# A change to a kernel

A Trainium2 kernel in raw Bass. Each change is traced through the code before it is run; then its result is given, and at the end why.

## The inputs

From the reference program:

~~~python
D_MODEL = 1024
BATCH = 1
SEQ = 512
DEPTH = 2
D_MIX = D_MODEL
LRU_WIDTH = D_MIX // 4
LRU_BLOCKS = 4
LRU_BLOCK_W = LRU_WIDTH // LRU_BLOCKS
CONV_WIDTH = 4
LRU_C = 8.0
MLA_HEADS = 6
MLA_NOPE = 64
MLA_ROPE = 32
MLA_V = 64
MLA_Q_RANK = 192
MLA_KV_RANK = 128
NSA_HEADS = 6
NSA_KV_HEADS = 2
NSA_GROUP = NSA_HEADS // NSA_KV_HEADS
NSA_HEAD_DIM = 64
NSA_KV = NSA_KV_HEADS * NSA_HEAD_DIM
CMP_LEN = 32
CMP_STRIDE = 16
CMP_HIDDEN = 128
SEL_LEN = 64
SEL_TOPK = 16
WINDOW = 512
FORCE_BONUS = 1.0e3
Q_BLOCK = 128
D_FF = 2816
N_EXPERTS = 8
TOP_K = 2
D_FF_EXPERT = 1408
N_DENSE = (DEPTH + 1) // 2
N_MOE = DEPTH // 2
ROPE_THETA = 10000.0
EPS = 1e-6
NEG_INF = -1.0e30
IN_SPLITS = (LRU_WIDTH, LRU_WIDTH,
             MLA_Q_RANK, MLA_KV_RANK, MLA_ROPE,
             NSA_HEADS * NSA_HEAD_DIM, NSA_KV, NSA_KV, NSA_KV, NSA_KV, NSA_KV, NSA_KV, 3 * NSA_HEADS)
IN_COLS = sum(IN_SPLITS)
kernel_name = 'hymba_style_lru_mla_nsa_moe_block'
~~~

The reference program's inputs, by name, type and shape:

~~~text
x: float32 [1, 512, 1024]
norm_mix: float32 [2, 1024]
w_in: float32 [2, 1024, 2034]
lru_conv_w: float32 [2, 4, 256]
lru_conv_b: float32 [2, 256]
lru_wa: float32 [2, 4, 64, 64]
lru_ba: float32 [2, 256]
lru_wx: float32 [2, 4, 64, 64]
lru_bx: float32 [2, 256]
lru_lambda: float32 [2, 256]
mla_q_norm: float32 [2, 192]
mla_w_uq: float32 [2, 192, 576]
mla_kv_norm: float32 [2, 128]
mla_w_ukv: float32 [2, 128, 768]
nsa_cmp_pos: float32 [2, 2, 32, 64]
nsa_cmp_w1: float32 [2, 2, 2048, 128]
nsa_cmp_w2: float32 [2, 2, 128, 64]
nsa_gate_b: float32 [2, 18]
w_out: float32 [2, 1024, 1024]
norm_ffn: float32 [2, 1024]
ffn_w_gate: float32 [1, 1024, 2816]
ffn_w_up: float32 [1, 1024, 2816]
ffn_w_down: float32 [1, 2816, 1024]
router_w: float32 [1, 1024, 8]
moe_w_gate: float32 [1, 8, 1024, 1408]
moe_w_up: float32 [1, 8, 1024, 1408]
moe_w_down: float32 [1, 8, 1408, 1024]
norm_final: float32 [1024]
~~~

## The kernel

This version passes the check below. Parts that the changes do not touch are left out, as marked.

~~~python
from contextlib import ExitStack
import concourse.bass as bass
from concourse import mybir
ALU = mybir.AluOpType
ACT = mybir.ActivationFunctionType
F32 = mybir.dt.float32
BF16 = mybir.dt.bfloat16
F16 = mybir.dt.float16
I32 = mybir.dt.int32
AX_X = mybir.AxisListType.X
P = 128
T = 512
TT = T // P
DM = 1024
KC = DM // P
DEPTH = 2
# ... lines 17 to 21 left out
NOPE, ROPE, HD = 64, 32, 64
# ... lines 23 to 30 left out
FE = 1408
# ... lines 32 to 48 left out
NF = len(FEAT)
# ... lines 50 to 69 left out
NW = NF + KC
GELU_ROOT = 0.7978845608028654
TANH_DUO, FINISH_DUO = 12, 14
WS, WR = 2, 3
# ... lines 74 to 80 left out
NPP = _at
# ... lines 82 to 87 left out
ITEMS = 2 * TT
# ... lines 89 to 95 left out
def trunk(nc, io, known):
    with ExitStack() as ctx:
# ... lines 98 to 106 left out
        def signal(family, *item, by=1):
            raised[family] = raised.get(family, 0) + by
            raised_to[(family,) + item] = raised[family]
            return sem_of(family), by
        def ready(family, *item):
            return sem_of(family), known[(family,) + item] if known else 1
# ... lines 113 to 119 left out
        ident = sb("ident", P)
        identb = sb("identb", P // 2)[:, :].bitcast(BF16)
        identh = sb("identh", P // 2)[:, :].bitcast(F16)
        lower = sb("lower", P)
        rot64 = sb("rot64", P)
        rot32 = sb("rot32", ROPE)
        ones = sb("ones", P)
        causal = sb("causal", T)
# ... lines 128 to 132 left out
        eps = sb("eps", 1)
        trig = sb("trig", 4 * T)
        cos64, sin64, cos32, sin32 = (trig[:, i * T:(i + 1) * T] for i in range(4))
        pp = sb("pp", DEPTH * NPP)
# ... lines 137 to 148 left out
        wring_hi, wring_lo = (v[:, :].bitcast(F16).rearrange("p (s k m) -> p s k m", s=WR, k=KC)
# ... lines 150 to 211 left out
        sq = room(2 * T).rearrange("p (s t) -> p s t", s=2)
        rms, rstd = room(T), room(T)
        early, early_sq = tmp[:, 2, :], tmp[:, 3, :]
# ... lines 215 to 271 left out
        bank = [ctx.enter_context(nc.psum_tensor(f"bank{i}", [P, T], F32)) for i in range(8)]
        RING = 8
# ... lines 274 to 276 left out
        ring_of = {}
        last_reader = {}
        dense_sems = ("gate_mm", "up_mm", "silu", "product", "act_ready", "down_mm", "y_added", "hi_ready", "lo_ready",
# ... lines 280 to 283 left out
        moe_sems = ("hi_ready", "lo_ready", "up_mm", "down_mm", "silu", "product", "act_ready", "y_out", "turned_mm",
# ... lines 285 to 293 left out
        def par(l, name, i=0, n=1):
            a = l * NPP + PC[name] + i
            return pp[:, a:a + n]
        def roped_tensor(name, c):
            return {"q": qn[:, c, :], "kc": kcT, "ks": ksT, "kw": kwT, "kpe": kpe[NOPE:DQK, :]}[name]
        def feat_index(name, c):
            return [(f[0], f[1]) for f in FEAT].index((name, c))
        still = identb.unsqueeze(1).broadcast_to([P, TT, P])
        def spare(pe, n, b, w, x):
# ... lines 303 to 311 stand in the diff
                for f in range(FC):
                    slot = f % GS
                    pe.wait_ge(D["lo_ready"], e * FC + f + 1)
                    pe.wait_ge(D["product"], e * FC + FC + last_in(2, f) + 1)
                    def gate_or_up(g, k):
                        return product(bank[2 * (f % 2) + g][:, :], gu_hi[:, slot, g, k, :], gu_lo[:, slot, g, k, :],
                                       hh[:, k, :], hl[:, k, :], k == 0, k == KC - 1)
                    if f == 0:
                        for k in range(KC):
                            pe.wait_ge(*ready("hl", 0, "ffn", k))
                            gate_mm = gate_or_up(0, k)
                            if k == KC - 1:
                                gate_mm.then_inc(D["gate_mm"], 1)
                            up_mm = gate_or_up(1, k)
                        up_mm.then_inc(D["up_mm"], 1)
                    else:
                        for k in range(KC):
                            gate_mm = gate_or_up(0, k)
                        gate_mm.then_inc(D["gate_mm"], 1)
                        for k in range(KC):
                            up_mm = gate_or_up(1, k)
                        up_mm.then_inc(D["up_mm"], 1)
                pe.wait_ge(D["wd_lo_ready"], e * FC + 2 * FC)
                pe.wait_ge(D["y_added"], e * KC + KC - 4 + 1)
                spare(pe, 8, bank[4], wd_hi[:, 0, 0:P], wd_hi[:, 0, 0:T])
                pe.wait_ge(D["act_ready"], e * FC + FC)
                for m in range(KC):
                    pe.wait_ge(D["y_added"], e * KC + KC + m - 4 + 1)
                    for f in range(FC):
                        mm = product(bank[4 + m % 4][:, :], wd_hi[:, f, m * P:(m + 1) * P],
                                     wd_lo[:, f, m * P:(m + 1) * P], act_hi[:, f, :], act_lo[:, f, :],
# ... lines 343 to 352 stand in the diff
                for i in range(TT):
                    t = slice(i * P, (i + 1) * P)
                    out = b[:, i * NE:(i + 1) * NE]
                    pe.matmul(out, hh[:, k, t], wrt_hi[:, k, :], start=(k == 0 and i == 0), stop=False,
                              skip_group_check=True)
                    pe.matmul(out, hh[:, k, t], wrt_lo[:, k, :], start=False, stop=False, skip_group_check=True)
                    mm = pe.matmul(out, hl[:, k, t], wrt_hi[:, k, :], start=False, stop=(k == KC - 1),
                                   skip_group_check=True)
                if k == KC - 1:
                    mm.then_inc(*signal("router_mm"))
                for i in range(TT):
                    ring_of[("tok_h", i)] = 4 + i
                    mm = pe.transpose(bank[4 + i][:, :].bitcast(BF16)[:, k * P:(k + 1) * P],
                                      hh[:, k, i * P:(i + 1) * P], identb)
                    if k == KC - 1:
                        mm.then_inc(*signal("tok_h_mm", i))
                if k < KC - 1:
                    spare(pe, 3, beside, identb, still)
            def turn_half(src, family, unit, dtype):
                for i in range(TT):
                    b = take((family, i), (family, i), 4)[:, :].bitcast(dtype)
                    for k in range(KC):
                        mm = pe.transpose(b[:, k * P:(k + 1) * P], src[:, k, i * P:(i + 1) * P], unit)
                    mm.then_inc(*signal(family + "_mm", i))
            b = take(("count",), ("places",), 4)
            spare(pe, 9, b, identb, still)
            pe.wait_ge(*ready("sel"))
            pe.wait_ge(*ready("counters"))
            for j in range(TT):
                mm = pe.matmul(b[:, TT * NE:(TT + 1) * NE], onesb, selb[:, j, :], start=(j == 0), stop=(j == TT - 1))
            for i in range(TT):
                for j in range(i + 1):
                    mm = pe.matmul(b[:, i * NE:(i + 1) * NE], lowerb if j == i else onesb, selb[:, j, :],
                                   start=(j == 0), stop=(j == i))
            mm.then_inc(*signal("count_mm"))
            turn_half(hl, "tok_l", identh, F16)
# ... lines 389 to 422 left out
        def experts_pe(pe, product):
# ... lines 424 to 476 left out
            def up_stream(G):
# ... lines 478 to 481 left out
                pe.wait_ge(M["product"], FC + G - 1)
# ... lines 483 to 531 left out
            with pe.If(over > 0):
                pe.wait_ge(M["gathered"], NE * KC)
                pe.wait_ge(M["product"], FC + NG)
                pe.wait_ge(M["turned"], TURNED[NE])
                pe.wait_ge(M["turned_last"], 1)
                with pe.Fori(1, ROUNDS) as r:
                    with pe.Fori(0, NE) as e:
# ... lines 539 to 549 left out
                        for f in range(FC):
                            pe.wait_ge(M["lo_ready"], n * FC + FC + f + 1)
                            pe.wait_ge(M["product"], n * FC + FC + last_in(2, f) + 1)
# ... lines 553 to 557 left out
                        pe.wait_ge(M["product"], n * FC + 2 * FC)
# ... lines 559 to 570 left out
        def experts_act(act):
# ... lines 572 to 579 left out
            def result(j, cap):
                out, src = results_part(j, cap)
                act.activation(out, src, ACT.Copy, scale=1.0 / (SW * SX)).then_inc(M["y_out"], 1)
            def turned(j, b, cap, by):
                out, src = turned_part(j, b, cap)
                act.copy(out, src).then_inc(M["turned"], by)
# ... lines 586 to 602 left out
            for G in range(NG):
                n, f = divmod(G, FC)
                act.wait_ge(M["up_mm"], G + 1)
                if G >= 2:
                    act.wait_ge(M["product"], FC + G - 1)
# ... lines 608 to 646 left out
            with act.If(over > 0):
                act.wait_ge(M["down_mm"], FC + NG)
                act.wait_ge(M["stored_last"], STORED[NE] - STORED[NE - 1])
                with act.Fori(1, ROUNDS) as r:
                    with act.Fori(0, NE) as e:
# ... lines 652 to 661 left out
                        for f in range(FC):
                            act.wait_ge(M["up_mm"], n * FC + f + 1)
                            act.wait_ge(M["product"], n * FC + FC + last_in(2, f) + 1)
# ... lines 665 to 679 left out
        def experts_dve(dve, places):
# ... lines 681 to 697 left out
            def split_product(b, two, three, cap, n_product, n_split):
                dve.scalar_tensor_tensor(out=eaf[:, two, 0:cap], in0=b[:, cap:2 * cap], scalar=1.0 / SW,
                                         in1=esg[:, two, 0:cap], op0=ALU.mult, op1=ALU.mult).then_inc(M["product"], 1)
                dve.wait_ge(M["product"], n_product)
# ... lines 702 to 794 left out
        def _(pe):
            place = [0]
            def take(job, reader, banks=RING):
                at = place[0] % banks
                place[0] = at + 1
                if at in last_reader:
                    pe.wait_ge(*ready(*last_reader[at]))
                last_reader[at] = reader
                ring_of[job] = at
                return bank[at]
            def emptied(*banks):
                for at in banks:
                    pe.wait_ge(*ready(*last_reader[at]))
            def norm_sum(tag, chunks, rows):
                b = take(("ssq",) + tag, ("rms",) + tag)
                for k in range(chunks):
                    pe.wait_ge(*ready("sq", *tag, k))
# ... lines 812 to 823 stand in the diff
                return pe.matmul(out, w_lo, x_hi, start=False, stop=last)
            pe.sem_inc(D["up_mm"], FC)
            pe.sem_inc(D["down_mm"], KC)
            pe.sem_inc(M["down_mm"], FC)
            pe.wait_ge(*ready("first_consts"))
            for l in range(DEPTH):
                place[0] = 1
# ... lines 831 to 847 stand in the diff
                            name, c, rows, p0 = FEAT[j]
                            J = NW * l + j
                            mm = product(pair[j][p0:p0 + rows, :], wring_hi[:, J % WR, k, 0:rows],
                                         wring_lo[:, J % WR, k, 0:rows], hh[:, k, :], hl[:, k, :], k == 0, k == KC - 1)
                            if k == KC - 1:
                                mm.then_inc(*signal("w_used", J))
                def hidden_beside(step, which):
# ... lines 855 to 857 left out
                    b = take(("hid", l, s), ("hid", l, s))
# ... lines 859 to 866 left out
                def feat(j):
# ... lines 868 to 872 left out
                    b = take(("feat", l, j), ("feat", l, j))
                    J = NW * l + j
                    pe.wait_ge(*ready("w_lo", J))
                    hidden = hidden_beside("feat", j)
                    for k in range(KC):
                        for _ in zip(range(LP // KC), hidden):
                            pass
                        mm = product(b[p0:p0 + rows, :], wring_hi[:, J % WR, k, 0:rows],
                                     wring_lo[:, J % WR, k, 0:rows], hh[:, k, :], hl[:, k, :], k == 0, k == KC - 1)
                    mm.then_inc(*signal("w_used", J))
                def tok(i):
                    if i == 0:
                        pe.wait_ge(*ready("wtok_lo", l))
                    b = take(("tok", l, i), ("tok", l, i))
                    t = slice(i * P, (i + 1) * P)
                    hidden = hidden_beside("tok", i)
                    for k in range(KC):
                        for _ in zip(range(LP // KC), hidden):
                            pass
                        mm = product(b[:, 0:TOKW], hh[:, k, t], hl[:, k, t], wtok_hi[:, k, :], wtok_lo[:, k, :],
                                     k == 0, k == KC - 1)
                    mm.then_inc(*signal("tok_mm", l, i))
                def rope_turn(which):
                    name, c = which
                    src = roped_tensor(name, c)
# ... lines 898 to 900 left out
                    b = take(("rot", l, name, c), ("roped", l, name, c))
                    pe.wait_ge(*(ready("kpe_up", l) if name == "kpe" else ready("feat", l, feat_index(name, c))))
                    if name == "kpe":
                        mm = pe.matmul(b[NOPE:DQK, :], rot32[NOPE:DQK, :], src, start=True, stop=True)
                    else:
                        mm = pe.matmul(b[:, :], rot64[:, :], src, start=True, stop=True)
# ... lines 907 to 909 left out
                def uq(h):
# ... lines 911 to 913 left out
                    b = take(("uq", l, h), ("qrope", l, h))
# ... lines 915 to 999 left out
                def turn(g):
                    u, i = divmod(g, TT)
                    if 0 < g < TT:
                        spare(pe, 2, out_bank[0], identb, still)
                    for ab in range(2):
# ... lines 1005 to 1010 left out
                        for kb in range(i + 1):
                            at = kb if ab == 0 else i - kb
                            mm = pe.transpose(turn_bank[n % 2][:, at * P:(at + 1) * P],
                                              Pt[u % 2][:, ab, OFF[i] + kb * P:OFF[i] + (kb + 1) * P],
                                              ident[:, :])
                        mm.then_inc(*signal("pt_mm", l, n))
                def values(u, kb):
# ... lines 1018 to 1020 left out
                    if opens and kb == 0:
# ... lines 1022 to 1024 left out
                        if before is not None:
                            pe.wait_ge(*ready("mix", l, before))
# ... lines 1027 to 1055 left out
                for m in range(KC):
                    J = NW * l + NF + m
                    b = take(("out", l, m), ("x_mixed", l, m))
                    pe.wait_ge(*ready("w_lo", J))
                    if m == 0:
                        spare(pe, 7, b, wring_hi[:, J % WR, 0, :], wring_hi[:, J % WR, 0:4, :])
                        pe.wait_ge(*ready("mix", l, 4))
                        pe.wait_ge(*ready("lru_out", l, LC - 1))
                    for k in range(KC):
                        mm = product(b[:, :], wring_hi[:, J % WR, k, :], wring_lo[:, J % WR, k, :], mixh[:, k, :],
                                     mixl[:, k, :], k == 0, k == KC - 1)
# ... lines 1067 to 1075 stand in the diff
        def _(act):
            norms = []
            def squares(tag, parts):
                for k, (src, r, wait) in enumerate(parts):
                    if wait is not None:
                        act.wait_ge(*wait)
                    if k >= 2:
                        act.wait_ge(*ready("ssq", *tag, k - 2))
                    act.activation(sq[0:r, k % 2, :], src, ACT.Square).then_inc(*signal("sq", *tag, k))
            def root(tag, parts, width):
                act.wait_ge(*ready("ssq", *tag, parts - 1))
# ... lines 1087 to 1093 stand in the diff
                root(tag, len(parts), width)
            def halves(tag):
                for k in range(KC):
                    act.wait_ge(*ready("hf", *tag, k))
                    act.activation(hh[:, k, :], hf[:, k % 2, :], ACT.Copy,
                                   scale=SX).then_inc(*signal("hh", *tag, k))
            def w_hi(J):
                act.wait_ge(*ready(f"wstage{J % WS}", J))
                if J >= WR:
                    act.wait_ge(*ready("w_used", J - WR))
                act.activation(wring_hi[:, J % WR, :, :], wstage[:, J % WS, :, :], ACT.Copy,
# ... lines 1105 to 1113 left out
            def dense_half(e, ahead):
                for f in range(FC):
                    act.wait_ge(D["gate_mm"], e * FC + f + 1)
                    act.wait_ge(D["product"], e * FC + FC + last_in(2, f) + 1)
                    act.activation(sg[:, f % 2, :], bank[2 * (f % 2)][:, :], ACT.Silu,
                                   scale=1.0 / (SW * SX)).then_inc(D["silu"], 1)
                    if f + LEAD < FC:
                        gu_hi_part(e, f + LEAD)
                        wd_hi_part(e, f + LEAD)
                    elif ahead:
                        gu_hi_part(e + 1, f + LEAD - FC)
            for name, dst in (("eps", eps), ("ones", ones), ("pp", pp)):
                act.dma_start(dst[:, :], io[name]).then_inc(*signal("first_consts", by=16))
            act.wait_ge(*ready("first_consts"))
            for l in range(DEPTH):
                if l > 0:
                    for J in range(NW * l, NW * l + WS):
                        w_hi(J)
                act.activation(rms[:, 0:1], eps[:, 0:1], ACT.Sqrt)
                if l == 0:
                    for k in range(KC):
# ... lines 1135 to 1138 left out
                        act.activation(first_sq(k), xT[:, k, :], ACT.Square).then_inc(*signal("sq", l, "mix", k))
                    for J in range(WS):
                        w_hi(J)
                else:
                    squares((l, "mix"), [(xT[:, KC - 1, :], P, x_ready(l, 0))])
                root((l, "mix"), 1, DM)
                halves((l, "mix"))
                for J in range(NW * l + WS, NW * l + WR):
# ... lines 1147 to 1150 left out
                def feat(j):
                    name, c, rows, p0 = FEAT[j]
                    act.wait_ge(*ready("w_used", NW * l + j))
                    b = bank[ring_of[("feat", l, j)]]
# ... lines 1155 to 1161 left out
                    if j < NF - 1:
                        w_hi(NW * l + j + WR)
# ... lines 1164 to 1169 left out
                def tok(i):
                    act.wait_ge(*ready("tok_mm", l, i))
                    act.activation(vtok[:, i, :], bank[ring_of[("tok", l, i)]][:, 0:TOKW], ACT.Copy,
                                   scale=1.0 / (SW * SX)).then_inc(*signal("tok", l, i))
                def latent_squares(which):
# ... lines 1175 to 1177 left out
                    else:
                        act.wait_ge(*ready("feat", l, feat_index("kvdn", 0)))
                        act.wait_ge(*ready("ssq", l, "q", 0))
# ... lines 1181 to 1183 left out
                def uq(h):
                    act.wait_ge(*ready("uq_mm", l, h))
                    act.activation(qh[0:DQK, h, :], bank[ring_of[("uq", l, h)]][0:DQK, :], ACT.Copy,
                                   scale=SCALE_MLA).then_inc(*signal("uq", l, h))
                def uk(j):
                    act.wait_ge(*ready("uk_mm", l, j))
                    b = bank[ring_of[("uk", l, j)]]
# ... lines 1191 to 1193 left out
                def uv(i):
# ... lines 1195 to 1197 left out
                    act.copy(vm[:, i, :], bank[ring_of[("uv", l, i)]][:, 0:HEADS * HD]).then_inc(*signal("uv", l, i))
# ... lines 1199 to 1218 left out
                def lru_gates(c):
# ... lines 1220 to 1222 left out
                    act.activation(sq[:, c, :], bank[ring_of[("lru", l, c, 0)]][:, :], ACT.Sigmoid,
                                   bias=par(l, "ba", c)).then_inc(*signal("lru", l, c, 0))
                    act.wait_ge(*ready("lru_mm", l, c, 1))
                    act.activation([rms, rstd][c], bank[ring_of[("lru", l, c, 1)]][:, :], ACT.Sigmoid,
                                   bias=par(l, "bx", c)).then_inc(*signal("lru", l, c, 1))
# ... lines 1228 to 1238 left out
                def lru_root(_):
                    for c in range(LC):
                        act.wait_ge(*ready("lru_step", "square", l, c))
                        act.activation(tmp[:, 2 + c, :], tmp[:, 2 + c, :],
                                       ACT.Sqrt).then_inc(*signal("lru_root", l, c))
                def turn_cmp(_):
                    for h in range(HEADS):
                        act.wait_ge(*ready("pct_mm", l, h))
                        act.copy(PTc[0:NCMP, h, :],
                                 bank[ring_of[("pct", l, h)]][0:NCMP, :]).then_inc(*signal("pct", l, h))
# ... lines 1249 to 1256 left out
                def exps(g):
# ... lines 1258 to 1261 left out
                    for ab in range(2):
                        n, N, at = 2 * g + ab, (i + 1) * P, 2 * i + ab
                        act.wait_ge(*ready("nmx", l, n))
                        act.activation(Pt[u % 2][:, ab, OFF[i]:OFF[i] + N], score_bank[n % 4][:, 0:N], ACT.Exp,
                                       bias=nmx[:, n % 8:n % 8 + 1], scale=-1.0,
                                       accum_out=ssum[:, u % 2, at:at + 1]).then_inc(*signal("p", l, n))
# ... lines 1268 to 1277 left out
                for g in range(ND + 3):
                    if g < ND:
                        exps(g)
                    if g == 2:
                        w_hi(NW * l + NF - 1 + WR)
# ... lines 1283 to 1286 left out
                for m in range(WR, KC):
                    w_hi(NW * l + NF + m)
# ... lines 1289 to 1295 left out
                act.activation(rms[:, 0:1], eps[:, 0:1], ACT.Sqrt)
                norm_rms((l, "ffn"), [(xT[:, KC - 1, :], P, ready("x_mixed", l, KC - 1))], DM)
                halves((l, "ffn"))
# ... lines 1299 to 1308 left out
                else:
                    for family, tok_, dtype in (("tok_h", tok_h, BF16), ("tok_l", tok_l, F16)):
                        for i in range(TT):
                            act.wait_ge(*ready(family + "_mm", i))
                            act.copy(tok_[:, i, :], bank[ring_of[(family, i)]][:, :].bitcast(dtype)
                                     ).then_inc(*signal(family, i))
                    experts_act(act)
            act.activation(rms_row[:, 0:1], eps[:, 0:1], ACT.Sqrt)
            for i in range(TT):
# ... lines 1318 to 1321 left out
                act.activation(rms_row[:, i:i + 1], total[:, i:i + 1], ACT.Sqrt, bias=eps[:, 0:1],
# ... lines 1323 to 1328 left out
        def _(dve):
            chained = sem("dve_chained")
            chain = [0]
            def link(ins):
                chain[0] += 1
                ins.then_inc(chained, 1)
# ... lines 1335 to 1346 stand in the diff
                if name == "hf":
                    lower_half(tag, KC - 1)
            def lower_half(tag, k):
                dve.wait_ge(*ready("hh", *tag, k))
                dve.scalar_tensor_tensor(out=hl[:, k, :], in0=hf[:, k % 2, :], scalar=SX, in1=hh[:, k, :],
                                         op0=ALU.mult, op1=ALU.subtract).then_inc(*signal("hl", *tag, k))
            def w_remainder(J):
                dve.wait_ge(*ready("w_hi", J))
                dve.scalar_tensor_tensor(out=wring_lo[:, J % WR, :, :], in0=wstage[:, J % WS, :, :], scalar=SW,
                                         in1=wring_hi[:, J % WR, :, :], op0=ALU.mult,
                                         op1=ALU.subtract).then_inc(*signal("w_lo", J))
            def keep(chunk, src, label):
                link(dve.tensor_scalar(mixh[:, chunk, :], src, SX, None, ALU.mult))
                dve.scalar_tensor_tensor(out=mixl[:, chunk, :], in0=src, scalar=SX, in1=mixh[:, chunk, :],
                                         op0=ALU.mult, op1=ALU.subtract).then_inc(*signal(*label))
            def rope(dst, src, rotated, cos, sin, a, b, label):
                link(dve.tensor_tensor(a, src, cos, ALU.mult))
                link(dve.tensor_tensor(b, rotated, sin, ALU.mult))
                if dst.shape != a.shape:
                    a, b = (v.unsqueeze(1).broadcast_to(list(dst.shape)) for v in (a, b))
                dve.tensor_tensor(dst, a, b, ALU.add).then_inc(*signal(*label))
# ... lines 1368 to 1378 left out
            def dense_half(e, ahead):
                for f in range(FC):
# ... lines 1381 to 1384 left out
                    dve.scalar_tensor_tensor(out=af[:, f % 2, :], in0=bank[2 * (f % 2) + 1][:, :],
                                             scalar=1.0 / SW, in1=sg[:, f % 2, :], op0=ALU.mult,
                                             op1=ALU.mult).then_inc(D["product"], 1)
                    dve.wait_ge(D["product"], e * FC + FC + f + 1)
# ... lines 1389 to 1398 left out
                for m in range(KC):
                    if not ahead and m >= KC - WS:
                        w_remainder(NW + m - (KC - WS))
# ... lines 1402 to 1405 left out
            dve.sem_inc(D["product"], FC)
            dve.sem_inc(D["y_added"], KC)
            dve.sem_inc(D["wd_lo_ready"], FC)
            dve.sem_inc(M["product"], FC)
            dve.sem_inc(M["lo_ready"], FC)
            dve.wait_ge(*ready("first_consts"))
            for l in range(DEPTH):
                if l == 0:
                    for k in range(1, KC):
                        dve.wait_ge(*ready("sq", l, "mix", k))
                        if k >= 2:
                            dve.wait_ge(*ready("summed", k - 1))
                        dve.tensor_tensor(early, first_sq(0) if k == 1 else early, first_sq(k),
# ... lines 1419 to 1470 left out
                def rope_step(which):
                    name, c = which
                    src = roped_tensor(name, c)
# ... lines 1474 to 1538 left out
                def cmp_probs(_):
# ... lines 1540 to 1549 left out
                    dve.reciprocal(ginv, gates).then_inc(*signal("ginv", l))
# ... lines 1551 to 1588 left out
                def scale(g):
# ... lines 1590 to 1600 left out
                    dve.reciprocal(r, r).then_inc(*signal("scale", l, g))
                    dve.wait_ge(*ready("scale", l, g))
                def scaled(n):
                    u, at = divmod(n, ITEMS)
# ... lines 1605 to 1629 left out
                for m in range(KC):
                    dve.wait_ge(*ready("w_used", NW * l + NF + m))
# ... lines 1632 to 1655 left out
                else:
# ... lines 1657 to 1675 left out
                    b = bank[ring_of[("count",)]]
# ... lines 1677 to 1680 left out
                    link(dve.tensor_tensor(cmp3, rank.unsqueeze(1).broadcast_to(square),
                                           rank.unsqueeze(2).broadcast_to(square), ALU.is_gt))
                    link(dve.tensor_reduce(rank, cmp3, AX_X, ALU.add))
                    link(dve.tensor_tensor(perm, rank.unsqueeze(1).broadcast_to(square),
                                           index.unsqueeze(2).broadcast_to(square), ALU.is_equal))
                    link(dve.tensor_tensor(cmp3, perm, index.unsqueeze(1).broadcast_to(square), ALU.mult))
                    link(dve.tensor_reduce(load, cmp3, AX_X, ALU.add))
                    dve.tensor_copy(order[:, :], load).then_inc(*signal("order"))
                    def by_rank(out, of_expert):
                        link(dve.tensor_tensor(cmp1, of_expert.unsqueeze(2).broadcast_to(full),
                                               perm.unsqueeze(1).broadcast_to(full), ALU.mult))
# ... lines 1692 to 1697 left out
                    def places():
# ... lines 1699 to 1701 left out
                        link(dve.reciprocal(rsm, rsm))
                        link(dve.tensor_tensor(lg, gate, rsm.unsqueeze(2).broadcast_to([P, TT, NE]), ALU.mult))
# ... lines 1704 to 1712 left out
                        for which, at, out in ((key_first, 0, gate_first), (key_second, TT, gate_second)):
                            link(dve.tensor_tensor(pick, key, which.unsqueeze(2).broadcast_to([P, TT, NE]), ALU.is_equal))
                            link(dve.tensor_tensor(pick, pick, gate, ALU.mult))
                            link(dve.tensor_reduce(out, pick, AX_X, ALU.add))
                            dve.tensor_scalar(row_index[:, at:at + TT], which, -1.0, None,
                                              ALU.add).then_inc(*signal("rows"))
                        link(dve.tensor_tensor(cmp3, count.unsqueeze(1).broadcast_to(square), perm, ALU.mult))
# ... lines 1720 to 1730 left out
            for i in range(TT + 1):
# ... lines 1732 to 1736 left out
                if i >= 1:
# ... lines 1738 to 1740 left out
                    if i == 1:
                        dve.reciprocal(rstd_row[:, 0:1], rms_row[:, 0:1]).then_inc(*signal("row_rstd"))
                        continue
                    link(dve.reciprocal(rstd_row[:, i - 1:i], rms_row[:, i - 1:i]))
                    dve.wait_ge(*ready("second_added", i - 1))
                    dve.scalar_tensor_tensor(out=first_row[i - 1], in0=second_row[i - 1], scalar=rstd_row[:, i - 1:i],
                                             in1=gfin, op0=ALU.mult, op1=ALU.mult).then_inc(*signal("out", i - 1))
        @block.gpsimd
        def _(pool):
            pool.wait_ge(*ready("consts"))
            pool.tensor_copy(identb, ident[:, :]).then_inc(*signal("by_pool", "unit"))
            pool.tensor_copy(identh, ident[:, :]).then_inc(*signal("by_pool", "unit"))
            pool.memset(iota[:, :], 0.0).then_inc(*signal("by_pool", "zeros"))
            pool.wait_ge(*ready("by_pool", "zeros"))
            def early_squares(tag, wait):
                for k in range(KC - 1):
                    pool.wait_ge(*wait(k))
                    if k == 0:
                        pool.tensor_tensor(early, xT[:, k, :], xT[:, k, :], ALU.mult).then_inc(*signal("early", *tag, k))
                        continue
                    if k >= 2:
                        pool.wait_ge(*ready("early", *tag, k - 1))
                    pool.tensor_tensor(early_sq, xT[:, k, :], xT[:, k, :], ALU.mult).then_inc(*signal("early_sq", *tag, k))
                    pool.wait_ge(*ready("early_sq", *tag, k))
                    pool.wait_ge(*ready("early", *tag, k - 1))
                    pool.tensor_tensor(early, early, early_sq, ALU.add).then_inc(*signal("early", *tag, k))
            for l in range(DEPTH):
                if l > 0:
                    early_squares((l, "mix"), lambda k: (D["y_added"], KC * HALVES + k + 1))
                for s, src in enumerate((kcT, vcT)):
# ... lines 1771 to 1775 left out
                    for g in range(2):
                        rows = src[g * HD:(g + 1) * HD, :]
# ... lines 1778 to 1788 left out
                if l == 0:
                    pool.wait_ge(*ready("nmx", l, 0))
                    blank = results_dram.rearrange("(p a) d -> p (a d)", p=P).rearrange("p (a n) -> p a n", n=256)
                    for a in range(0, blank.shape[1], 16):
                        n = min(16, blank.shape[1] - a)
                        pool.dma_start(blank[:, a:a + n, :], iota[:, 0:256].unsqueeze(1).broadcast_to([P, n, 256])
                                       ).then_inc(*signal("blank", by=16))
                pool.wait_ge(*ready("lru_out", l, LC - 1))
                early_squares((l, "ffn"), lambda k: ready("x_mixed", l, k))
                if l == 1:
                    pool.wait_ge(*ready("late_consts"))
                    pool.tensor_copy(lowerb, lower[:, :]).then_inc(*signal("counters"))
                    pool.tensor_copy(onesb, ones[:, :]).then_inc(*signal("counters"))
# ... lines 1802 to 1816 left out
        def _(sp):
            for k in range(0, KC, 2):
                sp.dma_start(xT[:, k:k + 2, :], io["x"][:, k * T:(k + 2) * T].rearrange("p (k t) -> p k t", k=2)
                             ).then_inc(*signal(f"x_loaded{k // 2}", by=16))
            def chunk(J):
                if J >= WS:
                    sp.wait_ge(*ready("w_lo", J - WS))
                sp.dma_start(wstage[:, J % WS, :, :], io["w_chunk"][J]).then_inc(*signal(f"wstage{J % WS}", J, by=16))
            for J in range(WS):
                chunk(J)
            for name, dst in (("ident", ident), ("causal", causal), ("rot64", rot64), ("rot32", rot32), ("cos64", cos64),
                              ("sin64", sin64), ("cos32", cos32), ("sin32", sin32), ("crow", crow)):
                sp.dma_start(dst[:, :], io[name]).then_inc(*signal("consts", by=16))
            sp.dma_start(cmask, io["cmask"]).then_inc(*signal("consts", by=16))
            for l in range(DEPTH):
                if l > 0:
                    sp.wait_ge(*x_ready(l, 0))
                for J in range(NW * l + WS, NW * (l + 1)):
                    chunk(J)
                    j = J - NW * l
# ... lines 1837 to 1847 left out
                    if j == 8 and l == 1:
                        sp.wait_ge(*ready("blank"))
                        sp.dma_start(iota[:, :], io["iota"]).then_inc(*signal("late_consts", by=16))
                        for name, dst in (("lower", lower), ("tri", tri), ("byrank", byrank)):
                            sp.dma_start(dst[:, :], io[name]).then_inc(*signal("late_consts", by=16))
# ... lines 1853 to 1864 left out
                for J in range(NW * (l + 1), NW * (l + 1) + WS):
# ... lines 1866 to 1871 left out
def tables(np):
    t = {}
    pos = np.arange(T, dtype=np.float32)
    def rope(d, rows, at):
# ... lines 1876 to 1880 left out
        for a in range(at, at + rows, d):
# ... lines 1882 to 1884 left out
    t["cos64"], t["sin64"] = rope(HD, P, 0)
    t["cos32"], t["sin32"] = rope(ROPE, ROPE, NOPE)
    t["sin32"][DQK:UQ] = t["sin32"][NOPE:DQK]
    t["ident"] = np.eye(P, dtype=np.float32)
    r = np.arange(P)
    t["rot64"] = (r[:, None] == (r ^ 32)[None, :]).astype(np.float32)
    t["rot32"] = ((r[:, None] % ROPE) == (np.arange(ROPE) ^ 16)[None, :]).astype(np.float32)
    t["ones"] = np.ones((P, P), np.float32)
# ... lines 1893 to 1896 left out
    t["causal"] = np.zeros((P, T), np.float32)
    t["causal"][:, T - P:] = np.where(r[None, :] <= r[:, None], 0.0, NEG)
# ... lines 1899 to 1906 left out
def kernel(x, norm_mix, w_in, lru_conv_w, lru_conv_b, lru_wa, lru_ba, lru_wx, lru_bx, lru_lambda,
# ... lines 1908 to 1913 left out
    A = np.asarray
# ... lines 1915 to 1919 left out
    pp = np.zeros((P, DEPTH, NPP), np.float32)
# ... lines 1921 to 1940 left out
    for l in range(DEPTH):
        w = w_in[l].reshape(KC, P, -1).transpose(1, 0, 2)
        for j, (name, c, rows, p0) in enumerate(FEAT):
            at = where[name][0] + c * P
# ... lines 1945 to 1975 left out
    dense = [A(v)[0].reshape(DM, 2, FE).transpose(1, 0, 2) for v in (ffn_w_gate, ffn_w_up)]
# ... lines 1977 to 1995 left out
~~~

## The check

Each version is built for the chip and then run in the instruction-level simulator with its race detector on. The run must end, and the outputs must be finite and agree with the reference within bounds. A version can fail by a data race, a semaphore race, a deadlock, NaN or inf, wrong values, a read of memory that it has not written, or a refusal by the build. The simulator fills memory that was never written with NaN and refuses most reads of bytes that still belong to an earlier tile.

## Change 1, to the kernel above

~~~diff
--- before.py
+++ after.py
@@ -303,9 +303,12 @@
             for _ in range(n):
                 pe.matmul(b[:, :].rearrange("p (k n) -> p k n", k=TT) if len(x.shape) == 3 else b[:, :], w, x,
                           start=True, stop=True)
-        def dense(pe, product):
+        rows_bank = {(0, "mix"): 0, (1, "mix"): 0, (0, "ffn"): 6, (1, "ffn"): 3}
+        def dense(pe, product, spread):
             pe.wait_ge(*ready(*last_reader[RING - 1]))
-            spare(pe, 26, bank[RING - 1], identb, still)
+            spare(pe, 4, bank[RING - 1], identb, still)
+            spread((0, "ffn"))
+            spare(pe, 7, bank[RING - 1], identb, still)
             for reader in last_reader.values():
                 pe.wait_ge(*ready(*reader))
             with pe.Fori(0, HALVES) as e:
@@ -343,10 +346,12 @@
                                      f == 0, f == FC - 1)
                     mm.then_inc(D["down_mm"], 1)
             pe.wait_ge(D["y_added"], KC * (HALVES + 1))
-        def route(pe, take, product):
+        def route(pe, take, product, spread):
             b = take(("router",), ("lg",), 4)
             pe.wait_ge(*ready("router_lo"))
-            spare(pe, 26, b, identb, still)
+            spare(pe, 4, b, identb, still)
+            spread((1, "ffn"))
+            spare(pe, 7, b, identb, still)
             beside = bank[(ring_of[("router",)] + 1) % 4]
             for k in range(KC):
                 pe.wait_ge(*ready("hl", 1, "ffn", k))
@@ -812,12 +817,24 @@
                     r = rows[k]
                     pe.matmul(b[:, :], ones[0:r, :], sq[0:r, k % 2, :], start=(k == 0),
                               stop=(k == chunks - 1)).then_inc(*signal("ssq", *tag, k))
+            def token_sums(b, squares_, first):
+                for i in range(TT):
+                    mm = pe.matmul(b[:, i:i + 1], squares_[:, i * P:(i + 1) * P], ones[:, 0:1], start=first and i == 0,
+                                   stop=True, skip_group_check=True)
+                return mm
+            def spread(tag):
+                at = rows_bank[tag]
+                if at in last_reader:
+                    pe.wait_ge(*ready(*last_reader[at]))
+                pe.wait_ge(*ready("rstd", "diagonal", *tag))
+                pe.matmul(bank[at][:, :], ones[:, :], sq[:, 1, :], start=True,
+                          stop=True).then_inc(*signal("ssq", "spread", *tag))
             def norm_sum_late(tag):
                 b = take(("ssq",) + tag, ("rms",) + tag)
                 pe.wait_ge(*ready("early", *tag, KC - 2))
-                pe.matmul(b[:, :], ones[:, :], early, start=True, stop=False)
+                token_sums(b, early, True)
                 pe.wait_ge(*ready("sq", *tag, 0))
-                pe.matmul(b[:, :], ones[:, :], sq[:, 0, :], start=False, stop=True).then_inc(*signal("ssq", *tag, 0))
+                token_sums(b, sq[:, 0, :], False).then_inc(*signal("ssq", *tag, 0))
             def product(out, w_hi, w_lo, x_hi, x_lo, first, last):
                 pe.matmul(out, w_hi, x_hi, start=first, stop=False)
                 pe.matmul(out, w_hi, x_lo, start=False, stop=False)
@@ -831,17 +848,20 @@
                 if l == 0:
                     b = take(("ssq", l, "mix"), ("rms", l, "mix"))
                     pe.wait_ge(*ready("summed", KC - 1))
-                    pe.matmul(b[:, :], ones[:, :], early, start=True, stop=True).then_inc(*signal("ssq", l, "mix", 0))
+                    token_sums(b, early, True).then_inc(*signal("ssq", l, "mix", 0))
                 else:
                     norm_sum_late((l, "mix"))
                 def first_feats():
                     pair = [take(("feat", l, j), ("feat", l, j)) for j in range(2)]
                     if l == 0:
-                        spare(pe, 6, pair[0], ones[:, :], early)
+                        spare(pe, 1, pair[0], ones[:, :], early)
+                    else:
+                        spare(pe, 4, pair[0], wring_hi[:, NW * l % WR, 0, :], wring_hi[:, NW * l % WR, 0:4, :])
+                    spread((l, "mix"))
                     for j in range(2):
                         pe.wait_ge(*ready("w_lo", NW * l + j))
                     if l > 0:
-                        spare(pe, 26, pair[0], wring_hi[:, NW * l % WR, 0, :], wring_hi[:, NW * l % WR, 0:4, :])
+                        spare(pe, 7, pair[0], wring_hi[:, NW * l % WR, 0, :], wring_hi[:, NW * l % WR, 0:4, :])
                     for k in range(KC):
                         pe.wait_ge(*ready("hl", l, "mix", k))
                         for j in range(2):
@@ -1067,9 +1087,9 @@
                     mm.then_inc(*signal("w_used", J))
                 norm_sum_late((l, "ffn"))
                 if l == 0:
-                    dense(pe, product)
+                    dense(pe, product, spread)
                 else:
-                    route(pe, take, product)
+                    route(pe, take, product, spread)
                     pe.wait_ge(*ready("places"))
                     experts_pe(pe, product)
         @block.scalar
@@ -1087,7 +1107,8 @@
                 if norms:
                     act.wait_ge(*ready("rstd", *norms[-1]))
                 norms.append(tag)
-                act.activation(rms[:, :], bank[ring_of[("ssq",) + tag]][:, :], ACT.Sqrt, bias=eps[:, 0:1],
+                n = TT if tag in rows_bank else T
+                act.activation(rms[:, 0:n], bank[ring_of[("ssq",) + tag]][:, 0:n], ACT.Sqrt, bias=eps[:, 0:1],
                                scale=1.0 / width).then_inc(*signal("rms", *tag))
             def norm_rms(tag, parts, width):
                 squares(tag, parts)
@@ -1335,12 +1356,24 @@
                 dve.wait_ge(chained, chain[0])
             def normed(tag, parts, name):
                 dve.wait_ge(*ready("rms", *tag))
-                dve.reciprocal(rstd, rms).then_inc(*signal("rstd", *tag))
-                dve.wait_ge(*ready("rstd", *tag))
+                inverse = rstd
+                if tag in rows_bank:
+                    dve.reciprocal(rstd[:, 0:TT], rms[:, 0:TT]).then_inc(*signal("rstd", *tag))
+                    dve.wait_ge(*ready("rstd", *tag))
+                    blocks = [P, TT, P]
+                    dve.tensor_tensor(sq[:, 1, :].rearrange("p (i t) -> p i t", i=TT),
+                                      ident[:, :].unsqueeze(1).broadcast_to(blocks),
+                                      rstd[:, 0:TT].unsqueeze(2).broadcast_to(blocks),
+                                      ALU.mult).then_inc(*signal("rstd", "diagonal", *tag))
+                    dve.wait_ge(*ready("ssq", "spread", *tag))
+                    inverse = bank[rows_bank[tag]]
+                else:
+                    dve.reciprocal(rstd, rms).then_inc(*signal("rstd", *tag))
+                    dve.wait_ge(*ready("rstd", *tag))
                 for k, (dst, src, gain, r) in enumerate(parts):
                     if name == "hf" and k >= 2:
                         dve.wait_ge(*ready("hl", *tag, k - 2))
-                    dve.scalar_tensor_tensor(out=dst, in0=src, scalar=gain, in1=rstd[0:r, :], op0=ALU.mult,
+                    dve.scalar_tensor_tensor(out=dst, in0=src, scalar=gain, in1=inverse[0:r, :], op0=ALU.mult,
                                              op1=ALU.mult).then_inc(*signal(name, *tag, k))
                     if name == "hf" and k >= 1:
                         lower_half(tag, k - 1)
~~~

### Trace

1. Hunks in order.
- `rows_bank` is new (banks 0, 0, 6, 3). `dense` and `route` gain `spread` and split 26 spares into 4 + spread + 7.
- `token_sums` writes PSUM columns 0..3. `spread` multiplies `ones` by `sq[:, 1, :]` into a whole bank and raises `ssq`. `norm_sum_late` uses `token_sums`.
- `first_feats` gets `spread((l, "mix"))` before the `w_lo` waits, and the spare counts change.
- The calls of `dense` and `route` pass `spread`.
- ACT `root` narrows to `rms[:, 0:4]` for the four tags.
- DVE `normed` takes a reciprocal of 4 columns, builds a diagonal in `sq[:, 1, :]` from `ident` and `rstd`, waits for the spread, and reads the PSUM bank as `in1`.

2. Arithmetic of the sums. `pe.matmul(b[:, i:i + 1], squares_[:, i * P:(i + 1) * P], ones[:, 0:1]` has K = 128 channels, M = 128 tokens and N = 1. Token i*128+p lands in partition p, column i. Only i = 0 of the first call has start. The Trainium skill's PSUM page says start clears the bits of the whole bank over the written quadrants, so columns 1, 2 and 3 overwrite. In the second call all four bits are set, so it adds. For l = 0 the single call overwrites four columns. The values are right.

3. Arithmetic of the spread. The diagonal is `ident[p, t] * rstd[p, i]` at column i*128+t. A product with all ones gives `rstd[t, i]` in every partition, the same row layout as the old `rstd`. Shapes are [128,128] by [128,512] fp32, exactly one bank. `inverse[0:r, :]` is [r, 512] in PSUM while `in0` is another operand. The printed buffers (`xT`, `hf`) are SBUF, so there is at most one PSUM tensor input, which is legal. The step-0 broadcasts are on free dims only.

4. Can the two kinds of increment on `rstd` and `ssq` confuse a wait? `signal("rstd", *tag)` and `signal("rstd", "diagonal", *tag)` are both raised by DVE, with a wait on the first between them. For (0, "mix") they are 1 and 2. `ssq` is raised only by PE: 1 for the sum, 2 for the spread. Matmuls complete in program order, per the skill's TensorE page. The keys are distinct, so waits address recorded totals. This closes.

5. Bank 0 for "mix". `place[0] = 1`, so the sum takes bank 1 and the pair takes 2 and 3. For l = 0 bank 0 has no reader yet. `spread` does not update `last_reader`, so can a later take of bank 0 overwrite what DVE still reads? `first_feats` waits for `ready("hl", l, "mix", k)` up to k = 7. `lower_half` 7 waits for `hh` 7, which waits for `hf` 7, the last read of bank 0. Later feats issue after that wait. For l = 1, `dense` ended with `pe.wait_ge(D["y_added"], KC * (HALVES + 1))`, after every gate read of bank 0. This closes.

6. Bank 6 in `dense`. The spares write bank 7, and the first pass writes banks 0 and 1 while waiting for `hl` k. Bank 6 is first written by down m = 2, after `act_ready` and after hl 7. The wait on `last_reader[6]` precedes the spread. No collision is found.

7. Bank 3 in `route`. The router takes place % 4, and `beside` is the next bank. The place after the `out` takes depends on lines 1027 to 1055, left out. If `out` m = 0 sits in bank 0, the sum is in bank 0, the router in 1 and `beside` in 2, leaving 3 free. `tok_h` uses 4 to 7. A `turn_half` take of bank 3 comes after hl 7. The printed lines give no conflict.

8. Can a cycle of waits form? For (0, "mix"): PE sums, ACT `root`, DVE reciprocal and diagonal, PE `spread`, DVE `hf`. In `first_feats` the spread stands before `w_lo`, so PE itself does not wait for those `w_lo` counts first. In `route`, `ready("router_lo")` stands before the spread; if DVE raised it after `normed`, the two would lock. Its producer is in the left-out lines. The old 26 spares between it and `hl` suggest it comes early, but that is not proof.

9. Who else uses `sq[:, 1, :]`? The late norms have one ACT square, in `sq[:, 0, :]`. Latent norms and `lru_gates` write slot 1 later, after PE has produced features, which follows the spread in PE order. DVE waits for `ready("ssq", "spread", *tag)`, so the next diagonal cannot overtake the previous spread. `room` may share bytes with other buffers; that layout is left out.

10. `rms` and `rstd`. ACT writes four columns and DVE reads four after `ready("rms", *tag)`. The next ACT root waits for `ready("rstd", *norms[-1])`, raised by the reciprocal. Columns 4..511 of either are not read for these tags. The latent tags keep the full-width path. This closes.

11. The new DVE operand `ident`: who writes it, and does DVE know? SP loads it under `signal("consts", by=16)`, after the x parts and the first WS = 2 weight chunks. Before this change the printed DVE code of the first norm reads only `pp` and data. Its printed wait is `dve.wait_ge(*ready("first_consts"))`, and that family covers `eps`, `ones` and `pp` from ACT's queue only.

12. Could another wait carry the order for (0, "mix")? DVE waits for `sq`, `summed` and `rms`. `rms` follows ACT's `w_hi(0)` and `w_hi(1)`, hence `wstage0` and `wstage1`. PE before the sum waits for `first_consts` and `summed`. None includes `consts`. The chunk DMAs were issued by SP before `ident`, and the DMA page says DMAs through the same engine are not ordered without their semaphore; here the awaited ones are also the earlier ones. GpSimd does wait for `consts`, but the first norm consumes nothing from it in the printed lines: `early` for l = 0 is summed by DVE from ACT squares.

13. Lines 1419 to 1470 could hold a DVE wait for `consts` before the first `normed`. They are left out. The separate `first_consts` group exists so that the gains in `pp` are usable before the bulk constants; a `consts` wait in front of the norm would defeat it. The rope tables are needed only afterwards. The diff adds no such wait. Even l = 0's spares use `ones` and `early` instead of `identb`, consistent with the identity not being ready there.

14. Weighing. Sums, spread, semaphores and bank reuse close on printed lines. The first-met suspect is the read `ident[:, :].unsqueeze(1).broadcast_to(blocks)` in `normed` at (0, "mix"), against the SP DMA into `ident`, with no printed wait between them. That is a DMA write and a DVE read with nothing ordering them. A read of memory not yet written would be the lesser form if the DMA is late. The `router_lo` position and the aliasing of `sq` rank below it. The forecast is a data race, tempered by the left-out DVE lines.

Verdict before the run: it fails with a data race (chance of passing: 40 in 100).

### Result

The version failed with a data race.

~~~text
RaceCondition: Single-core race (core 0)
READ(ident) without proper synchronization with prior op WRITE(ident) that updates consts to 16, but this READ only waited on consts >= 0. The prior op is SDMA packets on HWDGE queue of SP (qSPDynamicHW) engines 0,1,2,3,4,5,6,7,8,9,10,11,12,13,14,15 (#6 on engine 0).
Prior Instruction I-17662 :  SP DMACopy out=[dt.float32@ident_set:[[128, 128], [1, 128]]] in=[dt.float32@in_ident_set:[[128, 128], [1, 128]]] queue=qSPDynamicHW mode=Copy oob_is_err=True cce_op=AluOpType.bypass single_packet=False ant_dge_precooked=True  update:S[consts]+=16
Current Instruction I-14322 : DVE TensorTensor wait:S[rstd]>=1 out=[dt.float32@arena_set+32603:[[34176, 128], [1, 512]]] in=[dt.float32@ident_set:[[128, 128], [0, 4], [1, 128]], dt.float32@arena_set+33627:[[34176, 128], [1, 4], [0, 128]]] op=AluOpType.mult  update:S[rstd]++1
~~~

## Trying a fix

Step 11 found it and step 14 chose it: the SP DMA into `ident` raises `consts` to 16, while the DVE multiply in `normed`, the reader, has waited on `consts >= 0`. DVE needs a wait on the whole `consts` family before that read.

~~~diff
--- before.py
+++ after.py
@@ -1361,4 +1361,5 @@
                     dve.reciprocal(rstd[:, 0:TT], rms[:, 0:TT]).then_inc(*signal("rstd", *tag))
                     dve.wait_ge(*ready("rstd", *tag))
+                    dve.wait_ge(*ready("consts"))
                     blocks = [P, TT, P]
                     dve.tensor_tensor(sq[:, 1, :].rearrange("p (i t) -> p i t", i=TT),
~~~

The new wait asks for the recorded total of `consts`, so the load of `ident` has landed before DVE reads it. SP issues these loads after two chunks that wait for nothing, so no cycle is seen; later norms find the count already reached. What remains is a second race that the first hid, in the shared bytes of `sq`, in the banks of `spread`, or a deadlock at `router_lo`. The printed orders favour a pass. Chance of passing: 77 in 100.

The patched version passed the check.

The run confirms that one full `consts` wait before the diagonal is enough in the simulator; the patched version was not run on a chip. The patch cures the fault and keeps all of change 1. It gives up an overlap: the first diagonal now waits for ten loads, though it reads only `ident`. A family of its own for `ident` would avoid that. At the later norms the count already stands.

## Why change 1 failed

The DMA page of the Trainium skill gives the rule: data is known to have landed only once the DMA's full completion increment has arrived. Before change 1 no printed DVE line read `ident`, and Pool waits for `consts` before its copies. A chip is exposed too: a late load can put stale bytes in the diagonal and so wrong values in the chunks of the first norm. How often that happens is not run.

The trace in hindsight. Steps 11 and 12 decided it. Step 13 rested on left-out lines and on a guess about why `first_consts` exists; the message settles that no hidden wait preceded the read. Steps 7, 8 and 9 left doubts about bank 3, the place of `router_lo` and the bytes of `room`. The patched version keeps those lines and ran to the end with the race detector on, so the simulator finds no such fault in it. The read of unwritten memory named in step 14 is not run.

To carry over. When an edit makes an engine read a buffer that a DMA fills, find which semaphore that DMA raises and check that this engine waits, directly or through a chain, for a count that proves this DMA complete before the first new read. Where several loads in flight share the semaphore, as here, that is the total of them all.
